# A change to a kernel

A Trainium2 kernel in raw Bass. Each change is traced through the code before it is run; then its result is given, and at the end why.

## The inputs

From the reference program:

~~~python
D_MODEL = 1024
BATCH = 1
SEQ = 1024
DEPTH = 1
MIX_WIDTH = D_MODEL
HEAD_DIM = 64
ATT_WIDTH = MIX_WIDTH // 2
ATT_HEADS = ATT_WIDTH // HEAD_DIM
IDX_HEADS = 4
IDX_DIM = HEAD_DIM
TOPK_MAX = 256
Q_BLOCK = 128
ROPE_THETA = 10000.0
INDEXER_SCALE = (IDX_HEADS ** -0.5) * (IDX_DIM ** -0.5)
SSD_WIDTH = MIX_WIDTH - ATT_WIDTH
SSD_HEAD_DIM = 64
SSD_HEADS = SSD_WIDTH // SSD_HEAD_DIM
SSD_GROUPS = 2
D_STATE = 64
CONV_WIDTH = 4
CONV_CH = SSD_WIDTH + 2 * SSD_GROUPS * D_STATE
CHUNK = 128
N_GROUPS_MOE = 4
EXPERTS_PER_GROUP = 4
N_EXPERTS = N_GROUPS_MOE * EXPERTS_PER_GROUP
TOP_K_IN_GROUP = 2
EXPERT_FF = 256
ALPHA = (2 * DEPTH) ** 0.25
BETA = (8 * DEPTH) ** -0.25
LN_EPS = 1e-5
IN_SPLIT_SIZES = (ATT_WIDTH, HEAD_DIM, HEAD_DIM, IDX_HEADS * IDX_DIM, IDX_DIM, IDX_HEADS, SSD_WIDTH, CONV_CH, SSD_HEADS)
IN_WIDTH = sum(IN_SPLIT_SIZES)
IN_SPLIT_POINTS = tuple(int(v) for v in np.cumsum(IN_SPLIT_SIZES)[:-1])
DEPTH_2 = 2
GRID_W = 64
NA_WIN_H = 8
NA_WIN_W = 16
def setup_inputs(seed=0):
    out = dict(first_inputs(seed))
    for name, value in second_inputs(seed + 1).items():
        if name != "x":
            out[name + "_2"] = value
    return out
def setup_inputs(seed=0):
    import zlib
    import numpy as np
    out = dict(_drawn_inputs(seed))
    spreads = {}
    factors = {'b_route_group': 5.802, 'b_route_expert': 5.144, 'swa_sink_2': 8.0, 'mla_q_norm_2': 2.681}
    for name, (base, spread) in spreads.items():
        noise = np.random.default_rng([zlib.crc32(name.encode()), seed]).standard_normal(out[name].shape)
        drawn = base * np.exp(spread * noise) if base else spread * noise
        out[name] = jnp.asarray(drawn.astype(out[name].dtype))
    for name, factor in factors.items():
        out[name] = (out[name] * factor).astype(out[name].dtype)
    return out
~~~

## The kernel

This version passes the check below. Parts that the changes do not touch are left out, as marked.

~~~python
from contextlib import ExitStack
import numpy as np
import concourse.bass as bass
from concourse import mybir
F32 = mybir.dt.float32
F32R = mybir.dt.float32r
U32 = mybir.dt.uint32
U16 = mybir.dt.uint16
I16 = mybir.dt.int16
BF16 = mybir.dt.bfloat16
ALU = mybir.AluOpType
ACT = mybir.ActivationFunctionType
AX = mybir.AxisListType
P = 128
S = 1024
D = 1024
T = S // P
KD = D // P
HALF = 512
BANK = 512
HEADS = 8
HD = 64
# ... lines 23 to 25 left out
SSD_HEADS = 8
# ... lines 27 to 39 left out
GRID_W = 64
GRID_H = S // GRID_W
NA_HEADS = 4
NA_H = 8
NA_W = 16
# ... lines 45 to 51 left out
QUERY_CHUNKS = (0, 1, 4, 5, 6)
# ... lines 53 to 60 left out
        self.before = None
# ... lines 62 to 73 left out
        self.book = book
        self.drain = drain
        self.names = names + (("moved",) if meanwhile else ())
        self.meanwhile = meanwhile
    def __enter__(self):
        book = self.book
# ... lines 80 to 84 left out
        block = self.opened.enter_context(nc.Block(no_gpsimd_drain=not self.drain))
        old = runs_of(book.before.sems) if book.before else []
        @block.sync
        def _(sp):
            for some in old:
                sp.sem_clear(some)
            for to, what in self.meanwhile:
                sp.dma_start(to, what).then_inc(self.sems[-1], 16)
        self.block = block
# ... lines 94 to 99 left out
            def _(sp):
                sp.wait_ge(self.sems[-1], 16 * len(self.meanwhile))
# ... lines 102 to 104 left out
        self.book.before = self
# ... lines 106 to 109 left out
    def step(self, ins):
        ins.then_inc(self.sem, 1)
        self.n += 1
        self.eng.wait_ge(self.sem, self.n)
def tile(t, size=P):
    return slice(t * size, (t + 1) * size)
def spread(ap, shape):
    return ap.unsqueeze(len(shape) - 1).broadcast_to(shape)
def turn(book, ps, ident, rows, turned, width, gain=None, meanwhile=()):
# ... lines 119 to 123 left out
        def _(pe):
            for g, (c, h) in enumerate(groups):
                if g >= 8:
                    if g % 2:
                        pe.wait_ge(by_dve, g // 2 - 3)
                    else:
                        pe.wait_ge(by_act, g // 2 - 3)
                for j in range(4):
                    t = 4 * h + j
                    last = nc.tensor.transpose(ps[:, g % 8, tile(j)], rows[:, t, tile(c)], ident[:, :])
                last.then_inc(full, 1)
        @block.scalar
        def _(act):
            for g, (c, h) in enumerate(groups):
                if g % 2 == 0:
                    act.wait_ge(full, g + 1)
                    out = turned[:, c, tile(h, HALF)]
                    if gain is None:
                        nc.scalar.activation(out, ps[:, g % 8, :], ACT.Copy).then_inc(by_act, 1)
                    else:
                        nc.scalar.activation(out, ps[:, g % 8, :], ACT.Copy, scale=gain[:, c:c + 1]).then_inc(by_act, 1)
        @block.vector
        def _(dve):
            for g, (c, h) in enumerate(groups):
                if g % 2 == 1:
                    dve.wait_ge(full, g + 1)
                    out = turned[:, c, tile(h, HALF)]
                    if gain is None:
                        nc.vector.tensor_copy(out, ps[:, g % 8, :]).then_inc(by_dve, 1)
                    else:
                        nc.vector.tensor_scalar(out, ps[:, g % 8, :], gain[:, c:c + 1], None,
                                                ALU.mult).then_inc(by_dve, 1)
def turn_split(book, ps, ident, rows, high, low, width, gain=None):
    nc = book.nc
    groups = [(c, h) for c in range(width // P) for h in range(2)]
    with Stage(book, "turned_full", "high_ready", "low_ready") as (block, full, high_ready, low_ready):
        @block.tensor
        def _(pe):
            for g, (c, h) in enumerate(groups):
                if g >= 8:
                    pe.wait_ge(low_ready, g - 7)
                for j in range(4):
                    last = nc.tensor.transpose(ps[:, g % 8, tile(j)], rows[:, 4 * h + j, tile(c)], ident[:, :])
                last.then_inc(full, 1)
        @block.scalar
        def _(act):
            for g, (c, h) in enumerate(groups):
                act.wait_ge(full, g + 1)
                out = high[:, c, tile(h, HALF)]
                if gain is None:
                    nc.scalar.activation(out, ps[:, g % 8, :], ACT.Copy).then_inc(high_ready, 1)
                else:
                    nc.scalar.activation(out, ps[:, g % 8, :], ACT.Copy, scale=gain[:, c:c + 1]).then_inc(high_ready, 1)
        @block.vector
        def _(dve):
            for g, (c, h) in enumerate(groups):
                dve.wait_ge(high_ready, g + 1)
                out = low[:, c, tile(h, HALF)]
                top = high[:, c, tile(h, HALF)].bitcast(F32)
                if gain is None:
                    nc.vector.tensor_tensor(out, ps[:, g % 8, :], top, ALU.subtract).then_inc(low_ready, 1)
                else:
                    nc.vector.scalar_tensor_tensor(out=out, in0=ps[:, g % 8, :], scalar=gain[:, c:c + 1], in1=top,
                                                   op0=ALU.mult, op1=ALU.subtract).then_inc(low_ready, 1)
def split_products(nc, out, pairs, halfway=None):
    terms = [t for lh, ll, rh, rl in pairs for t in ((lh, rh), (lh, rl), (ll, rh))]
# ... lines 190 to 192 left out
        last = nc.tensor.matmul(out, left, right, start=(n == 0), stop=(n == len(terms) - 1))
    return last
def keep_busy(nc, out, ident, turns):
    for _ in range(turns):
# ... lines 197 to 203 stand in the diff
    halves = [(pair["keys"] + BANK - 1) // BANK for pair in pairs]
    half_first = [sum(halves[:p]) for p in range(N)]
    chunks = [pair["keys"] // P for pair in pairs]
# ... lines 207 to 209 left out
    start = [widest - pair["keys"] for pair in pairs]
    sinks = [pair["sink"] for pair in pairs[:PLACES]]
# ... lines 212 to 218 left out
    with ExitStack() as ctx, Stage(
# ... lines 220 to 223 left out
        sb = lambda name, shape: ctx.enter_context(nc.sbuf_tensor(f"{name}{book.count}", shape, F32))
# ... lines 225 to 238 left out
            def _(sp):
                for to, what in transfers:
                    sp.dma_start(to, what).then_inc(loaded, 16)
# ... lines 242 to 298 left out
        def _(act):
            def exponential(p, i):
# ... lines 301 to 310 left out
                nc.scalar.activation(probs[:, p % 2, i, cols], logits[:, p % PLACES, i, cols], ACT.Exp, scale=scale,
                                     bias=less[:, p % 4, i:i + 1],
# ... lines 313 to 340 left out
        def _(dve):
# ... lines 342 to 375 left out
            def write(p):
# ... lines 377 to 382 left out
                nc.vector.tensor_tensor(pair["out"].rearrange("p (h d) -> p h d", d=HD),
                                        ps[:, 7, tile(p % 2)].rearrange("p (h d) -> p h d", d=HD),
                                        spread(over[:, p % 2, :], [P, 2, HD]), ALU.mult).then_inc(written, 1)
            if any(s is not None for s in sinks):
                for n, sink in enumerate(sinks):
                    nc.vector.tensor_scalar(logits[:, n, :, widest:widest + 1].rearrange("p i o -> p (i o)"), sink,
                                            1.0 / scale, None, ALU.mult)
# ... lines 390 to 392 left out
            maxima(0)
            maxima(1)
            for p in range(N):
# ... lines 396 to 401 stand in the diff
            write(N - 2)
            write(N - 1)
def attend_latent(book, ps, ident, q, k, v, mix, scale, meanwhile):
    nc = book.nc
    H, PAIRS = MLA_HEADS, MLA_HEADS // 2
    N = T * H
    with ExitStack() as ctx, Stage(
            book, "scores_full", "logits_ready", "probs_ready", "turned_full", "act_copied", "dve_copied",
# ... lines 410 to 412 left out
        sb = lambda name, shape: ctx.enter_context(nc.sbuf_tensor(f"{name}{book.count}", shape, F32))
# ... lines 414 to 536 left out
                                   "turned_full", "first_cos", "cos_done", "sin_done", "rotated") as (block, *sems):
# ... lines 538 to 540 left out
        sb = lambda name, shape: ctx.enter_context(nc.sbuf_tensor(name, shape, F32))
# ... lines 542 to 546 left out
        def _(sp):
            for k in range(KD):
                sp.dma_start(wt[:, k, :, :], A["w_turned_index"][:, k]).then_inc(slab_in[k], 16)
                sp.dma_start(xt[:, k, :], A["xt"][tile(k), :]).then_inc(slab_in[k], 16)
            sp.dma_start(wr[:, :, :], A["w_rows_small"]).then_inc(w_rows_in, 16)
            for to, what in ((turner[:, :], A["turner64"]), (cos, halves(A["cos64"])), (sin, halves(A["sin64"]))):
                sp.dma_start(to, what).then_inc(tables_in, 16)
# ... lines 554 to 582 left out
        def _(pool):
            pool.wait_ge(tables_in, 48)
            for m in range(1, M):
                pool.wait_ge(kept, 2 * m + 2)
                nc.gpsimd.tensor_tensor(halves(by_cos[:, m, :]), halves(raw[:, INDEX_CHUNKS[m], :]), cos,
                                        ALU.mult).then_inc(cos_done, 1)
        @block.scalar
        def _(act):
            for m in range(M):
                for h in range(2):
                    act.wait_ge(full, 2 * m + h + 1)
                    nc.scalar.activation(raw[:, INDEX_CHUNKS[m], tile(h, HALF)], ps[:, 2 * m + h, :],
                                         ACT.Copy).then_inc(kept, 1)
            for t in range(T):
                act.wait_ge(small_full, t + 1)
                nc.scalar.activation(small[:, t, :], ps[:, 6 + t % 2, 0:SMALL], ACT.Copy).then_inc(small_read, 1)
# ... lines 599 to 617 left out
def choose_keys(book, ps, A, xt, raw, small, xbc, z, masks, moff, spare, turner, cos, sin, meanwhile):
# ... lines 619 to 637 left out
    with ExitStack() as ctx, Stage(book, "causal_in", "w_in0", "w_in1", "w_in2", "w_z_in", "edge_zero", "projected",
# ... lines 639 to 645 left out
        sb = lambda name, shape: ctx.enter_context(nc.sbuf_tensor(name, shape, F32))
# ... lines 647 to 684 left out
        def _(pool):
            nc.gpsimd.memset(xbc[:, :, 0:CONV - 1], 0.0).then_inc(edge_zero, 1)
            for n in range(ROTATED):
                pool.wait_ge(kept, kept_of[n])
                if n >= 1:
                    pool.wait_ge(rotated, n)
                nc.gpsimd.tensor_tensor(halves(by_cos), halves(raw[:, OTHER_CHUNKS[n], :]), cos,
                                        ALU.mult).then_inc(cos_done, 1)
# ... lines 693 to 741 left out
        def _(act):
# ... lines 743 to 748 left out
            def count(keys, edges, into):
                for n in range(NA):
                    width = score[ND + n].shape[1]
                    ins = nc.scalar.activation(over[:, n * S:n * S + width], keys[n], ACT.Sign,
                                               bias=edges[:, n:n + 1], accum_out=into[:, n:n + 1])
                chain.step(ins)
            def search(keys, edges, wanted, bits):
                for b in range(bits - 1, -1, -1):
                    count(keys, edges, signs)
                    for n in range(NA):
                        ins = nc.scalar.activation(taken[:, n:n + 1], signs[:, n:n + 1], ACT.Sign,
                                                   bias=wanted[:, n:n + 1])
                    chain.step(ins)
                    for n in range(NA):
                        ins = nc.scalar.activation(edges[:, n:n + 1], taken[:, n:n + 1], ACT.Identity,
                                                   bias=edges[:, n:n + 1], scale=-(2.0 ** (b - 1)))
# ... lines 765 to 786 left out
            for n in range(NA):
                ins = nc.scalar.activation(wanted_low[:, n:n + 1], signs[:, n:n + 1], ACT.Identity,
                                           bias=wanted_low[:, n:n + 1])
# ... lines 790 to 802 left out
        def _(dve):
# ... lines 804 to 902 left out
            for n, sc in enumerate(score):
# ... lines 904 to 921 left out
                chain.step(nc.vector.scalar_tensor_tensor(out=equal, in0=place, scalar=col(found, n), in1=equal,
                                                          op0=ALU.is_le, op1=ALU.mult))
                chain.step(nc.vector.tensor_tensor(above, above, equal, ALU.add))
# ... lines 925 to 937 stand in the diff
        u3 = sb("u3", [P, T, H])
        adt = sb("adt", [P, T, H])
        cum = sb("cum", [P, T, H])
        less_cum = sb("less_cum", [P, T, H])
        grown = sb("grown", [P, T, H])
# ... lines 943 to 952 stand in the diff
                for g in range(T * 2):
                    t, part = divmod(g, 2)
                    if g >= 6:
                        pe.wait_ge(read, g - 5)
# ... lines 957 to 959 left out
                    last.then_inc(full, 1)
                pe.wait_ge(adt_ready, 1)
                nc.tensor.matmul(ps[:, 6, 0:T * H], upto[:, :], adt[:, :, :].rearrange("p t h -> p (t h)"),
# ... lines 963 to 968 stand in the diff
                act.wait_ge(exp_x, 1)
                nc.scalar.activation(u1[:, :, :], u1[:, :, :], ACT.Exp, scale=-1.0).then_inc(exp_a, 1)
                act.wait_ge(one_more, 1)
                nc.scalar.activation(u3[:, :, :], u2[:, :, :], ACT.Ln).then_inc(logged, 1)
                for g in range(T * 2):
# ... lines 974 to 976 left out
                    nc.scalar.activation(xs[:, t, part * HALF:part * HALF + w], ps[:, g % 6, 0:w],
                                         ACT.Copy).then_inc(read, 1)
                act.wait_ge(cum_read, 1)
                nc.scalar.activation(grown[:, :, :], cum[:, :, :], ACT.Exp).then_inc(fades, 1)
                nc.scalar.activation(fade[:, :, :], u1[:, :, :], ACT.Exp).then_inc(fades, 1)
                nc.scalar.activation(last_fade[:, :, :], u2[:, :, :], ACT.Exp).then_inc(fades, 1)
            @block.vector
            def _(dve):
# ... lines 985 to 989 left out
                dve.wait_ge(exp_a, 2)
                nc.vector.tensor_scalar(u2[:, :, :], u1[:, :, :], 1.0, None, ALU.add).then_inc(one_more, 1)
                dve.wait_ge(one_more, 1)
                dve.wait_ge(logged, 1)
# ... lines 994 to 1002 left out
                rate = a_log[:, :].unsqueeze(1).broadcast_to([P, T, H])
                chain.step(nc.vector.tensor_tensor(adt[:, :, :], dt[:, :, :], rate, ALU.mult))
                nc.vector.tensor_scalar(adt[:, :, :], adt[:, :, :], -1.0, None, ALU.mult).then_inc(adt_ready, 1)
                dve.wait_ge(cum_full, 2)
                cums = ps[:, 6, 0:T * H].rearrange("p (t h) -> p t h", t=T)
                lasts = ps[:, 7, 0:T * H].rearrange("p (t h) -> p t h", t=T)
                chain.step(nc.vector.tensor_copy(cum[:, :, :], cums))
# ... lines 1010 to 1023 stand in the diff
            xdec = sb("xdec", [P, 2, H * HD])
            state = sb("state", [P, G * HD])
            state_new = sb("state_new", [P, G * HD])
            fade_pair = sb("fade_pair", [P, T, G])
            skipped = sb("skipped", [P, 2, H * HD])
            yo = sb("yo", [P, H * HD])
            junk = sb("junk2_ssd", [P, 2, HALF])
# ... lines 1031 to 1044 stand in the diff
                    if c >= 1:
                        pe.wait_ge(pairs_ready, 2 * c)
                    for g in range(2):
                        half = slice(g * STATE, (g + 1) * STATE)
# ... lines 1049 to 1056 stand in the diff
                        inside(c + 1)
                    pe.wait_ge(x_ready, c + 1)
                    if c >= 1:
# ... lines 1060 to 1072 left out
                    pe.wait_ge(pairs_ready, 2 * c + 2)
                    for h in range(H):
                        last = nc.tensor.matmul(ps[:, 4, h * HD:(h + 1) * HD], pairs[:, c % 2, h, :],
                                                xdt[:, c % 2, h * HD:(h + 1) * HD], start=True, stop=True,
                                                skip_group_check=True)
# ... lines 1078 to 1082 left out
            def _(act):
                def square(c):
                    act.wait_ge(gated, c + 1)
# ... lines 1086 to 1089 left out
                for c in range(T):
                    act.wait_ge(spans_full, c + 1)
                    if c >= 1:
                        act.wait_ge(pairs_ready, 2 * c)
                    for h in range(H):
                        ins = nc.scalar.activation(spans[:, h, :], ps[:, h // 4, tile(h % 4)], ACT.Exp,
                                                   bias=less_cum[:, c, h:h + 1])
                    ins.then_inc(spans_ready, 1)
# ... lines 1098 to 1101 left out
                act.wait_ge(means, 1)
                nc.scalar.activation(root[:, :], ss[:, :], ACT.Sqrt).then_inc(roots, 1)
            @block.gpsimd
# ... lines 1105 to 1110 stand in the diff
                        .then_inc(decayed, 1)
                pool.wait_ge(decayed, 2)
                for c in range(T):
                    if c >= 2:
                        pool.wait_ge(inner_full, c - 1)
                        pool.wait_ge(y_ready, c - 1)
                    nc.gpsimd.tensor_tensor(heads(xdt[:, c % 2, :]), heads(xs[:, c, 0:HALF]),
                                            spread(dt[:, c, :], [P, H, HD]), ALU.mult).then_inc(pool_steps, 1)
                    pool.wait_ge(pool_steps, c + 1)
                    nc.gpsimd.tensor_tensor(heads(xdec[:, c % 2, :]), heads(xdt[:, c % 2, :]),
                                            spread(fade[:, c, :], [P, H, HD]), ALU.mult).then_inc(x_ready, 1)
                    nc.gpsimd.tensor_tensor(heads(skipped[:, c % 2, :]), heads(xs[:, c, 0:HALF]),
                                            spread(skip[:, :], [P, H, HD]), ALU.mult).then_inc(skip_ready, 1)
            @block.vector
            def _(dve):
# ... lines 1126 to 1136 stand in the diff
                    if c >= 2:
                        dve.wait_ge(inner_full, c - 1)
                    for g in range(2):
# ... lines 1140 to 1151 stand in the diff
                    if c == 0:
                        dve.wait_ge(decayed, 2)
                        nc.vector.tensor_copy(state[:, :], ps[:, 6, 0:256]).then_inc(state_ready, 1)
                    else:
                        dve.wait_ge(outer_full, c)
                        chain.step(nc.vector.tensor_tensor(heads(state_new[:, :]), heads(state[:, :]),
                                                           spread(fade_pair[:, c, :], [P, G, HD]), ALU.mult))
# ... lines 1159 to 1161 left out
                    dve.wait_ge(inner_full, c + 1)
# ... lines 1163 to 1174 left out
                    dve.wait_ge(y_ready, c + 1)
                    nc.vector.tensor_tensor(y, y, z[:, c, :], ALU.mult).then_inc(gated, 1)
                dve.wait_ge(gated, T)
# ... lines 1178 to 1187 stand in the diff
    with ExitStack() as ctx, Stage(book, "w_in2", "w_in3", "rows_in0", "rows_in1", "rows_in2",
                                   "rows_in3", "rows_in4", "rows_in5", "rows_in6", "rows_in7",
                                   "group_squares", "group_means", "group_roots", "grouped", "split_full",
                                   "split_high", "split_low", "route_in", "high_ready",
                                   "low_ready", "gained", "full", "read", "squares", "means", "roots", "dve_steps",
                                   "normed", "turned_full", "turned_read", "routed", "kept0", "kept1", "kept2", "kept3",
# ... lines 1194 to 1202 left out
        w_high = ctx.enter_context(nc.sbuf_tensor(f"w_high{book.count}", [P, KD, D], F32R))
        w_low = ctx.enter_context(nc.sbuf_tensor(f"w_low{book.count}", [P, KD, D], F32R))
# ... lines 1205 to 1207 left out
        ss, root = stats[:, 0, 0:T], stats[:, 1, 0:T]
# ... lines 1209 to 1414 left out
def mix_out_norm(book, ps, A, ident, high, low, rows, gain, shift, stats, logit):
    nc = book.nc
    W = logit.shape[2]
    units = [(h, slice(4 * q, 4 * q + 4)) for h in range(2) for q in range(2)]
    with ExitStack() as ctx, Stage(book, "w_in0", "w_in1", "w_in2", "w_in3", "rows_in0", "rows_in1", "rows_in2",
# ... lines 1420 to 1429 left out
        w_high = ctx.enter_context(nc.sbuf_tensor(f"w_high{book.count}", [P, KD, D], F32R))
        w_low = ctx.enter_context(nc.sbuf_tensor(f"w_low{book.count}", [P, KD, D], F32R))
        turned = ctx.enter_context(nc.sbuf_tensor("turned_tiles", [P, 2, KD, P], F32))
        w_route = ctx.enter_context(nc.sbuf_tensor("w_route", [P, KD, W], F32))
        bias = ctx.enter_context(nc.sbuf_tensor("b_route", [P, W], F32))
        bn = ctx.enter_context(nc.sbuf_tensor(f"bn{book.count}", [P, T, 2, 6], F32))
        mv = ctx.enter_context(nc.sbuf_tensor(f"mv{book.count}", [P, T, 2], F32))
        var, root = stats[:, 0, 0:T], stats[:, 1, 0:T]
# ... lines 1438 to 1605 left out
def route_one(book, A, logit, picked, weights, raw, meanwhile):
    nc = book.nc
    GR, PER = 4, 4
    with ExitStack() as ctx, Stage(book, "shifted", "exps", "dve_steps", "falling_ready", meanwhile=meanwhile) as (
            block, shifted, exps, steps, falling_ready):
        sb = lambda name, shape: ctx.enter_context(nc.sbuf_tensor(name, shape, F32))
# ... lines 1612 to 1620 left out
        both = sb("both", [P, T, PER])
        inner = sb("inner", [P, T, PER])
# ... lines 1623 to 1625 left out
        def _(sp):
            for e in range(RAW_SLOTS):
                sp.dma_start(raw[:, e, :], A["expert_units_1"][e]).then_inc(A["raw_in"][e], 16)
        @block.scalar
        def _(act):
            act.wait_ge(shifted, 1)
            nc.scalar.activation(b[:, :, :], b[:, :, :], ACT.Exp).then_inc(exps, 1)
            act.wait_ge(shifted, 2)
            nc.scalar.activation(second_w, second_w, ACT.Exp).then_inc(exps, 1)
        @block.gpsimd
        def _(pool):
            for j in range(4):
                nc.gpsimd.memset(falling[:, :, j], float(4 - j)).then_inc(falling_ready, 1)
# ... lines 1639 to 1678 left out
def place_tokens(book, ps, A, picked, ones, consts, slots, block_tokens, block_expert, block_slot, expert_ends):
    nc = book.nc
    E = EXPERTS
# ... lines 1682 to 1686 left out
        sb = lambda name, shape: ctx.enter_context(nc.sbuf_tensor(name, shape, F32))
        both = sb("both_picked", [P, E, T])
        inside = sb("inside_row", [P, E, T])
# ... lines 1690 to 1725 left out
        def _(pool):
            nc.gpsimd.memset(inside[:, :, 1:T], 1.0).then_inc(rows_ready, 1)
            nc.gpsimd.memset(inside[:, :, 0:1], 0.0).then_inc(rows_ready, 1)
# ... lines 1729 to 1791 left out
        sb = lambda name, shape, dt=F32: ctx.enter_context(nc.sbuf_tensor(name, shape, dt))
# ... lines 1793 to 1859 left out
                def step(b, half):
                    if there(b + 3):
                        gather(b + 3, 1 - half)
# ... lines 1863 to 1912 left out
                def step(b, half):
                    if there(b + 1):
                        up(b + 1, 1 - half, (0, 1))
                    turn_hid(b)
                    if there(b + 1):
                        up(b + 1, 1 - half, (2, 3))
                    if there(b + 2):
                        turn_rows(b + 2, half)
                    down(b, half)
# ... lines 1922 to 2057 left out
        var, root = stats[:, 0, 0:T], stats[:, 1, 0:T]
# ... lines 2059 to 2064 left out
        def _(sp):
            sp.dma_start(gain[:, :], gain_from).then_inc(gain_in, 16)
            sp.dma_start(shift[:, :], shift_from).then_inc(shift_in, 16)
            for t in range(T):
                if t in BY_DVE:
                    sp.wait_ge(shifted_dve, BY_DVE.index(t) + 1)
                else:
                    sp.wait_ge(shifted, by_pool.index(t) + 1)
                sp.dma_start(after[:, t, :], rows[:, t, :]).then_inc(stored, 16)
            sp.wait_ge(stored, 16 * T)
# ... lines 2075 to 2150 left out
def project_two(book, ps, A, layer, ident, high, low, qk, places, rows_out, scratch, band, sink, stats, summed, meanwhile):
# ... lines 2152 to 2168 left out
    raw = scratch[:, 4:8, :].rearrange("p (j a) b -> p j (a b)", j=2)
    PLACES = 6
    junk = scratch[:, 2:4, :]
    ss, root = stats[:, 0, 0:T], stats[:, 1, 0:T]
    mine = bass.ds(layer * P, P)
    with ExitStack() as ctx, Stage(book, "rows_in0", "rows_in1", "rows_in2", "rows_in3", "rows_in4", "rows_in5",
# ... lines 2175 to 2185 left out
        w_low = ctx.enter_context(nc.sbuf_tensor(f"w_unit_low{book.count}", [P, SLOTS, UNIT], F32R))
# ... lines 2187 to 2234 left out
        def _(pe):
# ... lines 2236 to 2257 left out
            for g, (u, part) in enumerate(groups):
# ... lines 2259 to 2266 left out
                if kind == "rows":
                    W = WIDTHS[m]
# ... lines 2269 to 2287 left out
        def _(act):
# ... lines 2289 to 2311 left out
            def keep(g):
# ... lines 2313 to 2315 left out
                if kind == "rows":
                    W = WIDTHS[m]
# ... lines 2318 to 2416 left out
    H = MLA_HEADS
# ... lines 2418 to 2432 left out
    root = stats[:, 1, 0:2 * T].rearrange("p (t n) -> p t n", n=2)
# ... lines 2434 to 2439 left out
        sb = lambda name, shape: ctx.enter_context(nc.sbuf_tensor(f"{name}{book.count}", shape, F32))
# ... lines 2441 to 2454 left out
        def _(sp):
            sp.dma_start(gain[:, :], A["latent_gain"][mine]).then_inc(gain_in, 16)
            sp.dma_start(wq[:, :, :], A["mla_w_uq"][mine]).then_inc(w_in, 16)
            sp.dma_start(wkv[:, :], A["mla_w_ukv"][mine]).then_inc(w_in, 16)
            sp.dma_start(turner[:, :], A["turner96"]).then_inc(tables_in, 16)
            sp.dma_start(cos[:, :], A["cos96"]).then_inc(tables_in, 16)
            sp.dma_start(sin[:, :], A["sin96"]).then_inc(tables_in, 16)
# ... lines 2462 to 2571 left out
        def _(pool):
            pool.wait_ge(tables_in, 48)
            for n, what in enumerate(turning):
                pool.wait_ge(read, place[what] + 1)
                if n >= 2:
                    pool.wait_ge(rotated, n - 1)
                nc.gpsimd.tensor_tensor(by_cos[0:MLA_D, n % 2, :], turned(n), cos[0:MLA_D, tile(what[1], HALF)],
                                        ALU.mult).then_inc(cos_done, 1)
# ... lines 2580 to 2637 left out
        sb = lambda name, shape, dt=F32: ctx.enter_context(nc.sbuf_tensor(f"{name}{book.count}", shape, dt))
# ... lines 2639 to 2649 left out
        def _(sp):
            for what, to in units:
                sp.dma_start(to, what).then_inc(units_in, 16)
            sp.wait_ge(units_in, 16 * len(units))
        @block.tensor
        def _(pe):
            pe.wait_ge(aff_ready, 1)
            for j in range(T // 2):
                last = nc.tensor.transpose(ps[0:BOTH, 0, tile(j)], by_half[:, j, :, :].rearrange("p h e -> p (h e)"),
                                           ident[:, :])
            last.then_inc(aff_turned, 1)
            pe.wait_ge(chosen, 1)
            for n in range(4):
                last = nc.tensor.transpose(ps[:, 2, n * BOTH:(n + 1) * BOTH], lists[:, n, :], ident[0:BOTH, 0:BOTH])
            last.then_inc(slots_full, 1)
        @block.scalar
        def _(act):
            act.wait_ge(shifted, 1)
            nc.scalar.activation(aff[:, :, :], aff[:, :, :], ACT.Exp).then_inc(exps, 1)
# ... lines 2669 to 2702 left out
UNITS, UP_UNITS, RAW_UNITS = 12, 8, 6
# ... lines 2704 to 2707 left out
def experts_two(book, ps, A, layer, taken_in, summed, kept, ident, gain, gates, index, raw, rows_dram, sum_dram):
    nc = book.nc
    UP, RING, AHEAD = UP_UNITS, 6, 4
    with ExitStack() as ctx:
        sb = lambda name, shape, dt=F32: ctx.enter_context(nc.sbuf_tensor(f"{name}{book.count}", shape, dt))
# ... lines 2713 to 2726 left out
        with Stage(book, *unit_sems, "high_ready", "low_ready", "unit_used", "x_turned", "x_high_ready",
# ... lines 2728 to 2733 left out
            def _(sp):
                def load_unit(e, n):
                    sp.wait_ge(low_ready, e * UNITS + n - RAW_UNITS + 1)
                    sp.dma_start(raw[n % RAW_UNITS], expert_unit(A, layer, e, n)).then_inc(unit_in[n % RAW_UNITS], 16)
                for n in range(RAW_UNITS, UNITS):
                    load_unit(0, n)
                with sp.Fori(1, EXPERTS) as e:
                    for n in range(UNITS):
                        load_unit(e, n)
# ... lines 2743 to 2826 left out
            def _(act):
# ... lines 2828 to 2833 left out
                def high_x(e):
                    for h in range(2):
                        act.wait_ge(x_turned, 2 * e + h + 1)
                        for j in range(4):
                            c = 4 * h + j
                            ins = nc.scalar.activation(x_high[:, c, :], ps[:, h, tile(j)], ACT.Copy,
                                                       scale=gain[:, c:c + 1])
# ... lines 2841 to 2871 left out
            def _(dve):
# ... lines 2873 to 2886 left out
                def hidden(e, h):
# ... lines 2888 to 2891 left out
                def low_hid(e, h):
                    dve.wait_ge(h_high_ready, 2 * e + h + 1)
                    four = slice(4 * h, 4 * h + 4)
# ... lines 2895 to 2934 left out
def neighbourhood_pairs(qk, v, bias, bias_mid, out):
    pairs = []
# ... lines 2937 to 2949 left out
def sparse_pairs(raw, small, masks, moff, out):
    pairs = []
    for t in range(T):
        keys = (t + 1) * P
        mask = masks[:, moff[t]:moff[t] + keys]
        values = [small[:, c, V0:V0 + HD] for c in range(t + 1)]
        for j in range(HEADS // 2):
            pairs.append(dict(q=raw[:, j, tile(t)], k=(raw[0:HD, 6, 0:keys], raw[HD:P, 6, 0:keys]), keys=keys,
                              add=(mask, mask), values=(values, values), out=out[:, t, tile(j)], sink=None))
    return pairs
def window_pairs(qk, v, band, sink, out):
    pairs = []
# ... lines 2962 to 2972 left out
def block_one(book, ps, A, ident, ones, stats):
    nc = book.nc
    moff = [P * t * (t + 1) // 2 for t in range(T)]
    sb = lambda ctx, name, shape: ctx.enter_context(nc.sbuf_tensor(name, shape, F32))
    with ExitStack() as mid:
        heads_out = sb(mid, "heads_out", [P, T, D])
        ssd = heads_out[:, :, HALF:D]
        with ExitStack() as choice:
# ... lines 2981 to 2986 stand in the diff
                turner = sb(early, "turner", [P, P])
                cos, sin = ssd[:, 0:2, :], ssd[:, 2:4, :]
                upto = sb(early, "upto", [P, P])
# ... lines 2990 to 2996 stand in the diff
                    choose_keys(book, ps, A, xt, raw, small, xbc, z, masks, moff, ssd[:, 4:8, :], turner, cos, sin,
# ... lines 2998 to 3007 stand in the diff
            gain = sb(part, "ln1_gain", [P, D])
            shift = sb(part, "ln1_shift", [P, D])
            high = part.enter_context(nc.sbuf_tensor("mix_high", [P, KD, S], F32R))
            low = part.enter_context(nc.sbuf_tensor("mix_low", [P, KD, S], F32R))
            mix_out_norm(book, ps, A, ident, high, low, rows, (gain, A["ln1_g"].broadcast_to([P, D])),
                         (shift, A["ln1_b"].broadcast_to([P, D])), stats, logit[:, :, :])
        weights = sb(mid, "pick_weights", [P, 2, T])
        slots = mid.enter_context(nc.sbuf_tensor("slots", [P, 2, T], U32))
        with ExitStack() as part:
# ... lines 3017 to 3021 left out
            with ExitStack() as choice:
                picked = sb(choice, "picked", [P, 2, T, EXPERTS])
                consts = [sb(choice, "onwards", [P, P]), sb(choice, "count", [P, P]), sb(choice, "eights", [P, 8]),
# ... lines 3025 to 3038 left out
        def _(sp):
            for to, what in pairs:
                sp.dma_start(to, what).then_inc(loaded, 16)
            sp.wait_ge(loaded, 16 * len(pairs))
def block_two(book, ps, A, ident, stats):
    nc = book.nc
    sb = lambda ctx, name, shape, dt=F32: ctx.enter_context(nc.sbuf_tensor(f"{name}{book.count}", shape, dt))
# ... lines 3046 to 3053 left out
def layer_two(book, ps, A, layer, taken_in, summed, kept, ident, stats, sb):
    nc = book.nc
    with ExitStack() as whole:
# ... lines 3057 to 3066 left out
        with ExitStack() as attention:
# ... lines 3068 to 3073 left out
            with ExitStack() as near:
# ... lines 3075 to 3081 left out
                bias = sb(near, "na_bias", [P, NA_HEADS, (2 * NA_H - 2) * GRID_W])
# ... lines 3083 to 3107 left out
        with ExitStack() as part:
            more = sb(part, "more_raw", [P, RAW_UNITS - 4, 2048])
            as_units = mix[:, :, :].rearrange("p (n a) d -> p n (a d)", a=2)
            raw = [as_units[:, n, :] for n in range(4)] + [more[:, n, :] for n in range(RAW_UNITS - 4)]
# ... lines 3112 to 3115 left out
def finish_two(book, A, summed, stats, sb):
    nc = book.nc
    ss, root = stats[:, 0, 0:T], stats[:, 1, 0:T]
    with ExitStack() as ctx:
        rows = sb(ctx, "final_rows", [P, T, D])
# ... lines 3121 to 3124 left out
        with Stage(book, *row_sems, "gain_in", "squares", "means", "roots", "inverses", "scaled", "stored") as (
# ... lines 3126 to 3129 left out
            def _(sp):
                sp.dma_start(gain[:, :], A["final_norm"].broadcast_to([P, D])).then_inc(gain_in, 16)
                sp.wait_ge(summed, 16 * EXPERTS * LAYERS)
                for t in range(T):
                    sp.dma_start(rows[:, t, :], A["residual_rows"][:, t, :]).then_inc(row_in[t], 16)
                for t in range(T):
                    sp.wait_ge(scaled, t + 1)
                    sp.dma_start(A["out"][tile(t), :], out[:, t, :]).then_inc(stored, 16)
                sp.wait_ge(stored, 16 * T)
# ... lines 3139 to 3153 left out
            def _(dve):
                def scale(t):
# ... lines 3156 to 3170 left out
def program(nc, A):
    with ExitStack() as ctx:
        ps = ctx.enter_context(nc.psum_tensor("ps", [P, 8, BANK], F32))
        ident = ctx.enter_context(nc.sbuf_tensor("ident", [P, P], F32))
        ones = ctx.enter_context(nc.sbuf_tensor("ones", [P, P], F32))
        stats = ctx.enter_context(nc.sbuf_tensor("stats", [P, 2, 3 * T], F32))
        book = Book(nc)
# ... lines 3178 to 3186 left out
        load(book, [(ident[:, :], A["ident"]), (ones[:, :], A["ones"])])
        block_one(book, ps, A, ident, ones, stats)
        block_two(book, ps, A, ident, stats)
def constants():
    f = np.float32
    out = {"ident": np.eye(P, dtype=f), "ones": np.ones((P, P), f)}
# ... lines 3193 to 3199 stand in the diff
    out["causal"] = np.ascontiguousarray(hidden.T)
    def rope(dim, before, after):
        inv = (f(10000.0) ** (-np.arange(0, dim, 2, dtype=f) / f(dim))).astype(f)
        ang = np.arange(S, dtype=f)[:, None] * inv[None, :]
        c, s = np.cos(ang).astype(f).T, np.sin(ang).astype(f).T
        cos = np.concatenate([np.ones((before, S), f), c, c, np.ones((after, S), f)])
        sin = np.concatenate([np.zeros((before, S), f), s, s, np.zeros((after, S), f)])
# ... lines 3207 to 3217 left out
    inside = (c[None, :] >= first[:, None]) & (c[None, :] < first[:, None] + NA_W)
# ... lines 3219 to 3241 left out
    rows = lambda w: w.reshape(experts, KD, P, D).transpose(0, 2, 1, 3)
# ... lines 3243 to 3255 left out
    A = constants()
# ... lines 3257 to 3270 left out
        A[n] = i[n]
# ... lines 3272 to 3283 left out
    rows = np.concatenate([r(512, 768), r(768, 1024), r(1024, 1152), r(1696, 1824), r(1152, 1184)])
# ... lines 3285 to 3315 left out
    A = {n: nc.dram_tensor("in_" + n, a.shape, mybir.dt.from_np(a.dtype), kind="ExternalInput").ap()
         for n, a in arrays.items()}
# ... lines 3318 to 3321 left out
~~~

## The check

Each version is built for the chip and then run in the instruction-level simulator with its race detector on. The run must end, and the outputs must be finite and agree with the reference within bounds. A version can fail by a data race, a semaphore race, a deadlock, NaN or inf, wrong values, a read of memory that it has not written, or a refusal by the build. The simulator fills memory that was never written with NaN and refuses most reads of bytes that still belong to an earlier tile.

## Change 1, to the kernel above

~~~diff
--- before.py
+++ after.py
@@ -197,7 +197,7 @@
         nc.tensor.transpose(out, ident[:, :], ident[:, :])
 def halves(ap):
     return ap.rearrange("p (a b) -> p a b", a=2)
-def attend_pairs(book, ps, ident, pairs, scale, widest, tables=None):
+def attend_pairs(book, ps, ident, pairs, scale, widest, tables=None, gated=None):
     nc = book.nc
     N = len(pairs)
     PLACES, SUMS = 3, 5
@@ -396,6 +396,11 @@
                 if p + 2 < N:
                     maxima(p + 2)
                 copy_groups(p)
+                if gated and 4 <= p < 4 + T:
+                    rows, root, weight = gated
+                    nc.vector.scalar_tensor_tensor(out=rows[:, p - 4, :], in0=rows[:, p - 4, :],
+                                                   scalar=root[:, p - 4:p - 3], in1=weight, op0=ALU.mult,
+                                                   op1=ALU.mult)
                 if p >= 3:
                     write(p - 3)
             write(N - 3)
@@ -925,13 +930,13 @@
                 chain.step(nc.vector.tensor_scalar(sc, above, 0.0, HIDE, ALU.is_equal, ALU.mult))
 def state_space(book, ps, A, ident, ones, mixed, small, z, ssd, consts):
     nc = book.nc
-    upto, bias, a_log, skip, norm_w = consts
+    upto, bias, a_log, skip, hidden, places, root = consts
     H = SSD_HEADS
+    TH = T * H
     G = H // 2
     with ExitStack() as ctx:
         sb = lambda name, shape: ctx.enter_context(nc.sbuf_tensor(name, shape, F32))
         xs = sb("xs", [P, T, 5 * P])
-        hidden = sb("hidden", [P, 4, P])
         dt = sb("dt", [P, T, H])
         u1 = sb("u1", [P, T, H])
         u2 = sb("u2", [P, T, H])
@@ -943,10 +948,16 @@
         fade = sb("fade", [P, T, H])
         last_fade = sb("last_fade", [P, T, H])
         ss = sb("ss_ssd", [P, T])
-        root = sb("root_ssd", [P, T])
-        with Stage(book, "full", "read", "exp_a", "exp_x", "one_more", "logged", "adt_ready", "cum_full", "cum_read",
-                   "fades", "dve_steps", meanwhile=[(hidden[:, :, :], A["hidden"])]) as (
-                block, full, read, exp_a, exp_x, one_more, logged, adt_ready, cum_full, cum_read, fades, steps):
+        rounded = lambda name, shape: ctx.enter_context(nc.sbuf_tensor(name, shape, F32R))
+        ident_r = rounded("ident_r", [P, P])
+        hidden_r = rounded("hidden_r", [P, 4, P])
+        chunk_r = rounded("chunk_r", [TH, T, P])
+        cum_high = rounded("cum_high", [TH, P])
+        cum_low = sb("cum_low", [TH, P])
+        with Stage(book, "full", "read", "exp_a", "exp_x", "one_more", "logged", "adt_ready", "cum_full", "turned_full",
+                   "cum_read", "fades", "dve_steps") as (
+                block, full, read, exp_a, exp_x, one_more, logged, adt_ready, cum_full, turned_full, cum_read,
+                fades, steps):
             raw_dt = small[:, :, DT0:DT0 + H]
             @block.tensor
             def _(pe):
@@ -963,6 +974,13 @@
                                  start=True, stop=True).then_inc(cum_full, 1)
                 nc.tensor.matmul(ps[:, 7, 0:T * H], ones[:, :], adt[:, :, :].rearrange("p t h -> p (t h)"),
                                  start=True, stop=True).then_inc(cum_full, 1)
+                nc.tensor.matmul(ps[0:TH, 7, 2 * P:3 * P], adt[:, :, :].rearrange("p t h -> p (t h)"), upto[:, :],
+                                 start=True, stop=True, skip_group_check=True).then_inc(turned_full, 1)
+            @block.gpsimd
+            def _(pool):
+                nc.gpsimd.tensor_copy(ident_r[:, :], ident[:, :])
+                nc.gpsimd.tensor_copy(hidden_r[:, :, :], hidden[:, :].unsqueeze(1).broadcast_to([P, 4, P]))
+                nc.gpsimd.tensor_copy(chunk_r[:, :, :], spread(places[0:TH, H:H + T], [TH, T, P]))
             @block.scalar
             def _(act):
                 nc.scalar.activation(a_log[:, :], a_log[:, :], ACT.Exp).then_inc(exp_a, 1)
@@ -1010,14 +1028,19 @@
                 chain.step(nc.vector.tensor_scalar(less_cum[:, :, :], cum[:, :, :], -1.0, None, ALU.mult))
                 chain.step(nc.vector.tensor_copy(u2[:, :, :], lasts))
                 nc.vector.tensor_tensor(u1[:, :, :], u2[:, :, :], cum[:, :, :], ALU.subtract).then_inc(cum_read, 1)
-        with Stage(book, "a_upto_ready", "spans_full", "spans_ready", "pairs_full", "pairs_ready", "x_ready",
+                dve.wait_ge(turned_full, 1)
+                chain.step(nc.vector.tensor_copy(cum_high[:, :], ps[0:TH, 7, 2 * P:3 * P]))
+                nc.vector.tensor_tensor(cum_low[:, :], ps[0:TH, 7, 2 * P:3 * P], cum_high[:, :].bitcast(F32),
+                                        ALU.subtract)
+        with Stage(book, "sums_ready", "spans_full", "spans_ready", "pairs_full", "pairs_ready", "x_ready",
                    "inner_full", "outer_full", "state_full", "state_ready", "decayed", "skip_ready", "y_ready",
                    "gated", "squares", "means", "roots", "pool_steps", "dve_steps") as (
-                block, a_upto_ready, spans_full, spans_ready, pairs_full, pairs_ready, x_ready, inner_full,
+                block, sums_ready, spans_full, spans_ready, pairs_full, pairs_ready, x_ready, inner_full,
                 outer_full, state_full, state_ready, decayed, skip_ready, y_ready, gated, squares, means, roots,
                 pool_steps, steps), ExitStack() as inner:
             sb = lambda name, shape: inner.enter_context(nc.sbuf_tensor(name, shape, F32))
-            a_upto = sb("a_upto", [P, H, P])
+            sums_high = inner.enter_context(nc.sbuf_tensor("sums_high", [TH, H, P], F32R))
+            sums_low = inner.enter_context(nc.sbuf_tensor("sums_low", [TH, H, P], F32R))
             spans = sb("spans", [P, H, P])
             pairs = sb("pairs", [P, 2, H, P])
             xdt = sb("xdt", [P, 2, H * HD])
@@ -1031,14 +1054,18 @@
             @block.tensor
             def _(pe):
                 def span(c):
-                    pe.wait_ge(a_upto_ready, c + 1)
+                    if c == 0:
+                        pe.wait_ge(sums_ready, 2)
+                    if c >= 1:
+                        pe.wait_ge(spans_ready, c)
                     for h in range(2):
-                        if c >= 1 and h == 0:
-                            pe.wait_ge(spans_ready, c)
-                        nc.tensor.matmul(ps[:, h, :], ident[:, :], hidden[:, :, :].rearrange("p a b -> p (a b)"),
+                        four = slice(4 * h, 4 * h + 4)
+                        nc.tensor.matmul(ps[:, h, :], ident_r[:, :], hidden_r[:, :, :].rearrange("p a b -> p (a b)"),
                                          start=True, stop=False)
-                        last = nc.tensor.matmul(ps[:, h, :], ones[:, :],
-                                                a_upto[:, 4 * h:4 * h + 4, :].rearrange("p a b -> p (a b)"),
+                        nc.tensor.matmul(ps[:, h, :], chunk_r[:, c, :],
+                                         sums_high[:, four, :].rearrange("p a b -> p (a b)"), start=False, stop=False)
+                        last = nc.tensor.matmul(ps[:, h, :], chunk_r[:, c, :],
+                                                sums_low[:, four, :].rearrange("p a b -> p (a b)"),
                                                 start=False, stop=True)
                     last.then_inc(spans_full, 1)
                 def inside(c):
@@ -1049,8 +1076,8 @@
                         last = nc.tensor.matmul(ps[:, 2 + g, 0:P], mixed[half, 4, tile(c)], mixed[half, 5, tile(c)],
                                                 start=True, stop=True)
                     last.then_inc(pairs_full, 1)
+                inside(0)
                 span(0)
-                inside(0)
                 span(1)
                 for c in range(T):
                     if c + 1 < T:
@@ -1105,6 +1132,8 @@
             def _(pool):
                 def heads(ap):
                     return ap.rearrange("p (h d) -> p h d", d=HD)
+                nc.gpsimd.tensor_tensor(sums_low[:, :, :], cum_low[:, :].unsqueeze(1).broadcast_to([TH, H, P]),
+                                        spread(places[0:TH, 0:H], [TH, H, P]), ALU.mult).then_inc(sums_ready, 1)
                 for g in range(2):
                     half = slice(g * STATE, (g + 1) * STATE)
                     nc.gpsimd.tensor_copy(fade_pair[half, :, :], last_fade[half, :, g * G:(g + 1) * G])\
@@ -1126,11 +1155,6 @@
                 def heads(ap):
                     return ap.rearrange("p (h d) -> p h d", d=HD)
                 chain = Chain(dve, steps)
-                def steps_upto(c):
-                    if c >= 1:
-                        dve.wait_ge(spans_full, c)
-                    nc.vector.tensor_tensor(a_upto[:, :, :], upto[:, :].unsqueeze(1).broadcast_to([P, H, P]),
-                                            spread(adt[:, c, :], [P, H, P]), ALU.mult).then_inc(a_upto_ready, 1)
                 def pairs_of(c):
                     dve.wait_ge(spans_ready, c + 1)
                     dve.wait_ge(pairs_full, c + 1)
@@ -1140,12 +1164,11 @@
                         nc.vector.tensor_tensor(pairs[:, c % 2, 4 * g:4 * g + 4, :], spans[:, 4 * g:4 * g + 4, :],
                                                 ps[:, 2 + g, 0:P].unsqueeze(1).broadcast_to([P, 4, P]),
                                                 ALU.mult).then_inc(pairs_ready, 1)
-                steps_upto(0)
-                steps_upto(1)
+                nc.vector.tensor_tensor(sums_high[:, :, :],
+                                        cum_high[:, :].bitcast(F32).unsqueeze(1).broadcast_to([TH, H, P]),
+                                        spread(places[0:TH, 0:H], [TH, H, P]), ALU.mult).then_inc(sums_ready, 1)
                 pairs_of(0)
                 for c in range(T):
-                    if c + 2 < T:
-                        steps_upto(c + 2)
                     if c + 1 < T:
                         pairs_of(c + 1)
                     dve.wait_ge(state_full, c + 1)
@@ -1178,10 +1201,7 @@
                 dve.wait_ge(squares, T)
                 nc.vector.tensor_scalar(ss[:, :], ss[:, :], 1.0 / HALF, LN_EPS, ALU.mult, ALU.add).then_inc(means, 1)
                 dve.wait_ge(roots, 1)
-                chain.step(nc.vector.reciprocal(root[:, :], root[:, :]))
-                for c in range(T):
-                    nc.vector.scalar_tensor_tensor(out=ssd[:, c, :], in0=ssd[:, c, :], scalar=root[:, c:c + 1],
-                                                   in1=norm_w[:, :], op0=ALU.mult, op1=ALU.mult)
+                nc.vector.reciprocal(root[:, :], root[:, :])
 def mix_out_square(book, ps, A, mine, ident, high, low, w, gain_row, gain, rows, stats, junk, logit):
     nc = book.nc
     units = [(h, slice(4 * q, 4 * q + 4)) for h in range(2) for q in range(2)]
@@ -2981,6 +3001,8 @@
             raw = sb(choice, "raw", [P, ROPE_CHUNKS, S])
             small = sb(choice, "small", [P, T, SMALL])
             masks = sb(choice, "masks", [P, moff[T - 1] + S])
+            norm_w = sb(choice, "norm_w", [P, BANK])
+            root = sb(choice, "root_ssd", [P, T])
             with ExitStack() as early:
                 xbc = sb(early, "xbc", [P, XBC_CHUNKS, S + CONV - 1])
                 z = heads_out[:, :, 0:HALF]
@@ -2990,7 +3012,8 @@
                 dt_bias = sb(early, "dt_bias", [P, SSD_HEADS])
                 a_log = sb(early, "a_log", [P, SSD_HEADS])
                 skip = sb(early, "skip", [P, SSD_HEADS])
-                norm_w = sb(early, "norm_w", [P, BANK])
+                hidden = sb(early, "hidden", [P, P])
+                places = sb(early, "places", [P, SSD_HEADS + T])
                 with ExitStack() as projection:
                     xt = sb(projection, "xt", [P, KD, S])
                     project_index(book, ps, A, ident, xt, raw, small, turner, cos, sin)
@@ -2998,10 +3021,12 @@
                                 [(upto[:, :], A["upto"]), (dt_bias[:, :], A["dt_bias"].broadcast_to([P, SSD_HEADS])),
                                  (a_log[:, :], A["a_log"].broadcast_to([P, SSD_HEADS])),
                                  (skip[:, :], A["d_skip"].broadcast_to([P, SSD_HEADS])),
+                                 (hidden[:, :], A["hidden"]), (places[:, :], A["places"]),
                                  (norm_w[:, :], A["ssd_norm_w"].broadcast_to([P, BANK]))])
                 state_space(book, ps, A, ident, ones, xbc[:, :, 0:S], small, z, ssd,
-                            (upto, dt_bias, a_log, skip, norm_w))
-            attend_pairs(book, ps, ident, sparse_pairs(raw, small, masks, moff, heads_out), HD ** -0.5, S)
+                            (upto, dt_bias, a_log, skip, hidden, places, root))
+            attend_pairs(book, ps, ident, sparse_pairs(raw, small, masks, moff, heads_out), HD ** -0.5, S,
+                         gated=(ssd, root, norm_w[:, :]))
         rows = heads_out
         logit = sb(mid, "logit", [P, T, 4 + EXPERTS])
         with ExitStack() as part:
@@ -3193,7 +3218,10 @@
     out["upto"] = np.triu(np.ones((P, P), f))
     out["onwards"] = np.tril(np.ones((P, P), f))
     hidden = np.where(np.arange(P)[:, None] <= np.arange(P)[None, :], f(0), f(HIDE)).astype(f)
-    out["hidden"] = np.ascontiguousarray(np.broadcast_to(hidden[:, None, :], (P, 4, P)))
+    out["hidden"] = hidden
+    row = np.arange(P)[:, None]
+    out["places"] = np.concatenate([row % SSD_HEADS == np.arange(SSD_HEADS), row // SSD_HEADS == np.arange(T)],
+                                   axis=1).astype(f)
     out["count"] = np.ascontiguousarray(np.broadcast_to(np.arange(P, dtype=f), (P, P)))
     out["eights"] = np.ascontiguousarray(np.broadcast_to(np.arange(8, dtype=f) * P, (P, 8)))
     out["token"] = np.arange(S, dtype=f).reshape(T, P).T
~~~

### Trace

1. The hunks, in order.
- `attend_pairs` gains `gated=None`. Its Vector loop gains a gate on `rows[:, p - 4, :]` for p = 4 to 11.
- `state_space` takes `hidden, places, root` through `consts`, and TH = 64.
- New buffers are `ident_r`, `hidden_r`, `chunk_r` and `cum_high` (F32R) and `cum_low` (F32). The first stage loses `meanwhile` and gains `turned_full`.
- TensorE gains a third matmul into `ps[0:64, 7, 256:384]`. Pool gains three copies with no increment.
- Vector gains a wait on `turned_full`, then writes `cum_high` and `cum_low`.
- Second stage: `a_upto` becomes `sums_high` and `sums_low`. `span` uses three F32R matmuls into banks 0 and 1, and `inside(0)` moves ahead of `span(0)`. `steps_upto` goes, and the final gate loop moves to attention.
- `block_one` moves `norm_w` and `root` to `choice`, adds `hidden` and `places` to `early`, and loads both constants. `constants` changes `hidden` to [P, P] and adds `places` [P, 16].

2. The gate. `sparse_pairs` makes 8 × 4 = 32 pairs. At p = 4 the loop gates row 0 with `root[:, 0:1]`, at p = 7 row 3, and at p = 11 row 7 with `root[:, 7:8]`. Each chunk is gated once. Pair outputs are `out[:, t, tile(j)]` with j = 0 to 3, columns 0 to 511 of `heads_out`; `ssd` is columns 512 to 1023. No overlap. The inputs start at partition 0, so they share a quadrant. Other callers leave `gated` at None.

3. Are `root` and `norm_w` alive and written there? Both live in `choice`, which encloses `attend_pairs`. `norm_w` arrives by the transfers given to `choose_keys`. The ACT Sqrt writes `root`, and Vector waits on `roots` and takes the reciprocal in place. The first reader is Vector in the next stage, past the stage end. The old code ended that stage with uncounted Vector writes of `ssd` in the same position. The Block option printed concerns only the gpsimd drain.

4. The mathematics of the sums. The added matmul has lhsT = `adt` as [128, 64] and rhs = `upto` [128, 128]. Row t·8+h, column j therefore holds the running sum of `adt[:, t, h]` up to j. `places[row, 0:8]` is 1 where row % 8 == h, and `places[row, 8:16]` is 1 where row // 8 == t. For c = 3, `chunk_r[:, 3, :]` is 1 on rows 24 to 31, and `sums_high` keeps row 24+h in block h. The product is cum[3, h, j] on every output partition, as `ones` with `a_upto` gave before. `hidden_r` repeats [P, P] four times, as the old DRAM constant did. High plus low retains nearly all the fp32 value. The values agree.

5. Operand legality. Every F32R operand has an engine writer: Pool copies `ident_r`, `hidden_r` and `chunk_r`, while Vector and Pool write the two sums. No added Pool line touches PSUM. Both operands of each span matmul are F32R, the output is 512 fp32 in one bank, and K = 64 starts at partition 0. The PSUM outputs are fp32. `cum_low` has one PSUM input and one SBUF input. `chain.step` after `cum_high` separates its write from its next read. Twelve names unpack into twelve in the first stage, and no name is lost in the second.

6. The second stage's waits. `sums_ready` gets one increment from Pool and one from Vector, and TensorE waits for 2, so neither subset passes early. `span(1)` waits `spans_ready` ≥ 1, which ACT gives after `spans_full` ≥ 1. `span(c)` for a middle c = 4 waits for 4, and c = 7 waits for 7, which frees banks 0 and 1. `steps_upto` also waited on `spans_full`, but only to protect `a_upto`. The new sums are written once, so that wait is not missed. `inside(0)` has no wait and uses banks 2 and 3, which the first stage's finished work leaves free. No cycle appears.

7. Are the three uncounted Pool copies ordered before TensorE? The block may skip the gpsimd drain (`no_gpsimd_drain=not self.drain`), and the default of `drain` is left out. TensorE first reads `ident_r` after `pe.wait_ge(sums_ready, 2)`, and one of those increments belongs to the later Pool `tensor_tensor`. The GPSIMD engine page of the Trainium skill has each core begin the next instruction after finishing its share of the previous one, with completion needing all eight cores. That increment therefore covers the copies, although `sums_low` spans only 64 partitions. No Pool instruction reads the copies' results.

8. `cum_low` is written by Vector at the end of one stage and read by Pool at the start of the next, across the stage end. `hidden` and `places` are read from the stage after `choose_keys`. Its `sp` wait covers `16 * (2 + len(meanwhile))`, so both have landed.

9. Bank 7 in the first stage. TensorE issues three matmuls in sequence: bank 6 with `cum_full` 1, bank 7 columns 0:64 with `cum_full` 2, then bank 7 columns 256:384 with `turned_full` 1. Vector runs `dve.wait_ge(cum_full, 2)`, copies `cums` from bank 6, writes `less_cum`, then runs `chain.step(nc.vector.tensor_copy(u2[:, :, :], lasts))`, where `lasts` is `ps[:, 7, 0:T * H]`. Does anything hold that read until the third matmul ends? `dve.wait_ge(turned_full, 1)` stands only after `cum_read`, two instructions later. Nor does TensorE wait for Vector between its second and third matmuls.

10. So a TensorE write of partitions 0 to 63 of bank 7 and a Vector read of partitions 0 to 127 of bank 7 are unordered. They share bank × quadrants 0 and 1, though the columns differ. The Trainium skill's PSUM page says disjoint columns in one bank and quadrant still collide, that hardware does not arbitrate, and that guards go by bank × quadrant. Before the change the second matmul was the last into bank 7 and `cum_full` 2 covered it. `skip_group_check=True` concerns accumulation groups, not this order.

11. Could timing hide it? The third matmul runs while Vector does two short operations, so the overlap may be narrow. A detector that goes by order sees no edge; one that compares only bytes sees disjoint columns. Attention also puts two places in bank 7 (`tile(p % 2)`), but its waits are left out.

12. Space. `state_space` grows by about 10 KiB per partition, and the full total cannot be formed. The visible large buffers leave room.

13. Weighing. Values, lifetimes, counts and waits hold. The one fault is the unordered bank 7 pair of step 9, in the first stage of `state_space`. It is a bank conflict between TensorE and Vector, subject to whether the check goes by bank or by bytes. The forecast is a data race, with a pass still quite possible.

Verdict before the run: it fails with a data race (chance of passing: 45 in 100).

### Result

The version failed with a data race.

~~~text
PsumBankConflict: PSUM bank conflict (core 0): DVE READ(ps) and the earlier PE WRITE(ps) both use PSUM bank 7, partitions 0-31, and nothing orders them: the earlier instruction is PE instruction #475 and engine DVE is only synchronized with PE instructions through #474.
Prior Instruction I-1832 :  PE Matmult out=[dt.float32@ps_set+3840:[[4096, 64], [1, 128]]] in=[dt.float32@upto_set:[[128, 128], [1, 128]], dt.float32@adt_set:[[64, 128], [1, 64]]] start_tensor_calc=True stop_tensor_calc=True tile_size=(128, 64) tile_position=(0, 0)  update:S[turned_full_4]++1
Current Instruction I-1918 : DVE TensorCopy wait:S[dve_steps_4]>=14 out=[dt.float32@u2_set:[[64, 128], [1, 64]]] in=[dt.float32@ps_set+3584:[[4096, 128], [1, 64]]]  update:S[dve_steps_4]++1
~~~

## Trying a fix

Steps 9 and 10 found this: I-1832 is the `turned_full` matmul, PE #475, and I-1918 the `lasts` copy, while `cum_full` 2 orders DVE only through #474. The wait on `turned_full` must precede that copy; moving it suffices and keeps the bank layout.

~~~diff
--- before.py
+++ after.py
@@ -1027,7 +1027,7 @@
                 chain.step(nc.vector.tensor_copy(cum[:, :, :], cums))
                 chain.step(nc.vector.tensor_scalar(less_cum[:, :, :], cum[:, :, :], -1.0, None, ALU.mult))
+                dve.wait_ge(turned_full, 1)
                 chain.step(nc.vector.tensor_copy(u2[:, :, :], lasts))
                 nc.vector.tensor_tensor(u1[:, :, :], u2[:, :, :], cum[:, :, :], ALU.subtract).then_inc(cum_read, 1)
-                dve.wait_ge(turned_full, 1)
                 chain.step(nc.vector.tensor_copy(cum_high[:, :], ps[0:TH, 7, 2 * P:3 * P]))
                 nc.vector.tensor_tensor(cum_low[:, :], ps[0:TH, 7, 2 * P:3 * P], cum_high[:, :].bitcast(F32),
~~~

Every Vector read of bank 7 in this stage now follows the last TensorE write there. The third matmul waits for nothing from Vector after `adt_ready`, so no cycle arises. Its `start=True` clears status bits, not the data in columns 0 to 63. Counts and space stay as they were. The remaining risk is a second fault behind this one: the uncounted Pool copies, or the rounding of the F32R sums. A pass is likely. Chance of passing: 80 in 100.

The patched version passed the check.

The run bears out the cause: with `dve.wait_ge(turned_full, 1)` ahead of the `lasts` copy the version passed, though the patched version was not run on a chip. The patch cures the fault and keeps all of the change. It gives up the overlap of the third matmul with the `u2` and `u1` steps, and so with what waits on `cum_read`. Moving that wait is not the only cure, though the try says that it must precede the copy: a wait of TensorE for `cum_read` before the third matmul would order the pair the other way, and was not tried.

## Why change 1 failed

The rule comes from the message and from the Trainium skill's PSUM page: two engines may not touch one bank and quadrant at once, even at disjoint columns. In the kernel before the change the `ones` matmul was the stage's last printed write into that bank, and its `cum_full` increment covered the read. A run on the chip could go wrong if the accesses overlap (error 1004, wrong read data). Whether timing makes them overlap is not run.

The trace in hindsight. Step 9 decided it: it found no wait between the third matmul and the `u2` copy, and step 10 gave the bank and quadrant rule.

Step 5 is false in "K = 64 starts at partition 0", said of each span matmul. The `ident_r` and `hidden_r` one has K = 128; only the two with `chunk_r` have 64.

The first result settles step 11's doubt: the checker objects by bank, though the columns are disjoint. Step 7 noted that the default of `drain` is left out, and step 11 that the attention waits are; step 12 left the space total unformed. The forecast did not rest on these, and the patched version passed with those parts unchanged.

To carry over. When a matmul is added after the one whose semaphore guards a PSUM bank's readers, check that every other engine's read or write of that bank and quadrant is ordered with the new write too, even at disjoint columns.
